# A change to a kernel

A Trainium2 kernel in raw Bass. Each change is traced through the code before it is run; then its result is given, and at the end why.

## The inputs

From the reference program:

~~~python
D_MODEL = 1024
BATCH = 1
SEQ = 1024
DEPTH = 1
DEC_BATCH = 1
DEC_SEQ = 32
PAST_LEN = 256
CHUNK = 64
HEAD_DIM = 64
N_HEADS_FOX = D_MODEL // (2 * HEAD_DIM)
N_HEADS_SWA = D_MODEL // (2 * HEAD_DIM)
N_KV_SWA = 2
GQA_GROUP = N_HEADS_SWA // N_KV_SWA
WINDOW = 128
WIN_CHUNKS = WINDOW // CHUNK
BAND = (WIN_CHUNKS + 1) * CHUNK
Q_BLOCK = 128
NUM_BUCKETS = 32
MAX_DISTANCE = 128
D_FOX = N_HEADS_FOX * HEAD_DIM
D_SWA_Q = N_HEADS_SWA * HEAD_DIM
D_SWA_KV = N_KV_SWA * HEAD_DIM
D_MIX = D_FOX + D_SWA_Q
N_IN = 3 * D_FOX + N_HEADS_FOX + D_SWA_Q + 2 * D_SWA_KV
SPLIT_POINTS = (D_FOX, 2 * D_FOX, 3 * D_FOX, 3 * D_FOX + N_HEADS_FOX,
                3 * D_FOX + N_HEADS_FOX + D_SWA_Q,
                3 * D_FOX + N_HEADS_FOX + D_SWA_Q + D_SWA_KV)
D_FF = -(-8 * D_MODEL // (3 * 256)) * 256
ATTN_SCALE = HEAD_DIM ** -0.5
RMS_EPS = 1e-6
FORGET_BIAS_MEAN = 2.0
NEG_INF = -1e30
kernel_name = "hymba_fox_swa_streaming_step"
_drawn_inputs = setup_inputs
def setup_inputs(seed: int = 0) -> dict:
    key = jax.random.key(seed)
    ks = jax.random.split(key, 20)
    nrm = lambda k, shape, scale: jax.random.normal(k, shape, jnp.float32) * scale
    swa_len = min(WINDOW, PAST_LEN)
    return {
        "x_prompt": nrm(ks[0], (BATCH, SEQ, D_MODEL), 1.0),
        "x_sample": nrm(ks[1], (DEC_BATCH, DEC_SEQ, D_MODEL), 1.0),
        "cache_fox_k": nrm(ks[2], (DEPTH, DEC_BATCH, PAST_LEN, N_HEADS_FOX, HEAD_DIM), 1.0),
        "cache_fox_v": nrm(ks[3], (DEPTH, DEC_BATCH, PAST_LEN, N_HEADS_FOX, HEAD_DIM), 1.0),
        "cache_fox_logf": jax.nn.log_sigmoid(FORGET_BIAS_MEAN + nrm(ks[4], (DEPTH, DEC_BATCH, PAST_LEN, N_HEADS_FOX), 1.0)),
        "cache_swa_k": nrm(ks[5], (DEPTH, DEC_BATCH, swa_len, N_KV_SWA, HEAD_DIM), 1.0),
        "cache_swa_v": nrm(ks[6], (DEPTH, DEC_BATCH, swa_len, N_KV_SWA, HEAD_DIM), 1.0),
        "rel_bias": nrm(ks[7], (NUM_BUCKETS, N_HEADS_SWA), 0.5),
        "g_attn": 1.0 + nrm(ks[8], (DEPTH, D_MODEL), 0.02),
        "w_in": nrm(ks[9], (DEPTH, D_MODEL, N_IN), D_MODEL ** -0.5),
        "b_forget": FORGET_BIAS_MEAN + nrm(ks[10], (DEPTH, N_HEADS_FOX), 0.1),
        "sinks": nrm(ks[11], (DEPTH, N_HEADS_SWA), 0.5),
        "g_out_a": 1.0 + nrm(ks[12], (DEPTH, D_FOX), 0.02),
        "g_out_b": 1.0 + nrm(ks[13], (DEPTH, D_SWA_Q), 0.02),
        "w_out": nrm(ks[14], (DEPTH, D_MIX, D_MODEL), D_MIX ** -0.5),
        "g_ffn": 1.0 + nrm(ks[15], (DEPTH, D_MODEL), 0.02),
        "w_gate": nrm(ks[16], (DEPTH, D_MODEL, D_FF), D_MODEL ** -0.5),
        "w_up": nrm(ks[17], (DEPTH, D_MODEL, D_FF), D_MODEL ** -0.5),
        "w_down": nrm(ks[18], (DEPTH, D_FF, D_MODEL), D_FF ** -0.5),
        "g_final": 1.0 + nrm(ks[19], (D_MODEL,), 0.02),
    }
def setup_inputs(seed=0):
    import zlib
    import numpy as np
    out = dict(_drawn_inputs(seed))
    spreads = {}
    factors = {'sinks': 8.0, 'g_out_a': 5.353, 'g_out_b': 5.293, 'g_ffn': 5.109, 'g_final': 2.833}
    for name, (base, spread) in spreads.items():
        noise = np.random.default_rng([zlib.crc32(name.encode()), seed]).standard_normal(out[name].shape)
        drawn = base * np.exp(spread * noise) if base else spread * noise
        out[name] = __import__('jax').numpy.asarray(drawn.astype(out[name].dtype))
    for name, factor in factors.items():
        out[name] = (out[name] * factor).astype(out[name].dtype)
    return out
~~~

## The kernel

This version passes the check below. Parts that the changes do not touch are left out, as marked.

~~~python
import numpy as np
from contextlib import ExitStack
import concourse.bass as bass
from concourse import mybir
F32 = mybir.dt.float32
F32R = mybir.dt.float32r
BF16 = mybir.dt.bfloat16
ALU = mybir.AluOpType
ACT = mybir.ActivationFunctionType
P = 128
D = 1024
KB = D // P
SEQ = 1024
DEC = 32
TOK = SEQ + DEC
TILES = 9
# ... lines 17 to 34 left out
def rows_of(t):
    return P if t < TILES - 1 else DEC
W_SK, W_SV, W_SQ = 0, 1, 2
def w_fox(i, x):
    return 6 + 3 * i + x
NW = 6 + 3 * PAIRS
SPLIT_F = 0
SPLIT_OUT = 1 + NW
SPLIT_FFN = SPLIT_OUT + KB
WU = [(half, t) for half in range(2) for t in range(TILES)]
NWU = len(WU)
# ... lines 46 to 52 left out
FCH = ((0, 512), (512, 512), (SEQ, DEC))
# ... lines 54 to 63 left out
FU = make_fox()
NFU = len(FU)
NX = PAIRS * NFU
# ... lines 67 to 90 left out
OUT_K = (4, 5, 6, 7, 0, 1, 2, 3)
OUT_AT = tuple(NX - NFU + n for n in (0, 0, 1, 1, 5, 6, 7, 8))
# ... lines 93 to 97 left out
def make_schedule():
# ... lines 99 to 102 left out
    def task(place, kind, *args):
# ... lines 104 to 160 left out
    def turned(place):
        i, kind, t0, count = pending[0]
# ... lines 163 to 183 left out
    for v in range(-LEAD, NX + 2):
# ... lines 185 to 208 left out
        if j == 5 and 0 <= v < NX:
            task(("x", v, 3), "amx", i, 2)
        for i_, at_, part_, a_ in VALUES_AT:
            if at_ == v and part_ == 3:
                task(("x", v, part_), "fv", i_, *a_)
        if v > NX - NFU:
            rows_turned(("x", v, 3), min(v - (NX - NFU), TILES + 1))
        if j == 3 and 0 <= v < NX:
            task(("x", v, 4), "amx", i, 1)
# ... lines 218 to 220 left out
PLAN, TASKS, HELD = make_schedule()
NT = len(TASKS)
T_OF = {(_kind, *_a): _n for _n, (_kind, _a) in enumerate(TASKS)}
BANK_OF, BEFORE = {}, {}
for _k, (_item, _banks) in enumerate(HELD):
# ... lines 226 to 233 stand in the diff
    return sum(kind in BY_DVE for kind, _ in TASKS[:n + 1])
def rows_out(n):
    return sum(kind == "fv" for kind, _ in TASKS[:n + 1])
def bank_free(item):
    waits = []
    for p in BEFORE[item]:
        if p is None:
            continue
        if p[0] == "mw":
            waits.append(("w_ttr", 4 * (p[1] + 1)))
        elif p[0] == "mx":
            waits.append(("x_ttr", 2 * (NSEG * p[1] + p[2] + 1)))
        else:
            kind = TASKS[p[1]][0]
            if kind == "fv":
                waits.append(("fv_out", rows_out(p[1])))
                continue
            if kind in BY_ACT:
                waits.append(("ev_act", act_done(p[1])))
            if kind in BY_DVE:
                waits.append(("ev_dve", dve_done(p[1])))
    return sorted(set(waits))
ALL_ACT, ALL_DVE, ALL_LO = act_done(NT - 1), dve_done(NT - 1), lo_done(3 * NW - 1)
STORES = [n for n, (kind, a) in enumerate(TASKS) if kind in ("sk", "fk", "fv") or (kind == "sv" and a[0] >= 4)]
def plan(*place):
    return PLAN.get(place, [])
# ... lines 260 to 272 left out
def build(nc, x_p, x_s, ck_fox, cv_fox, cl_fox, ck_swa, cv_swa, rel_bias, g_attn, w_in, b_forget, sinks,
# ... lines 274 to 288 left out
    with ExitStack() as ctx:
# ... lines 290 to 298 left out
        (ident, tri, mask_l0, mask_l1, mask_r0, mask_r1, small, lft, negc, minus, clog), at = lay(
            1184,
            ("ident", [P, P], F32), ("tri", [P, P], BF16),
            ("mask_l0", [P, P], BF16), ("mask_l1", [P, P], BF16), ("mask_r0", [P, P], BF16), ("mask_r1", [P, P], BF16),
            ("small", [P, 224], F32), ("lft", [P, TILES, NH], F32), ("negc", [P, 11, NH], F32),
            ("minus", [P, P], F32R), ("clog", [P, 2, NH], F32))
# ... lines 305 to 307 left out
        raw2d = [r[:].rearrange("p k m -> p (k m)") for r in raw]
# ... lines 309 to 317 left out
        (bias, bias_t), spw_at = lay(end, ("bias", [P, NH, 2 * P], F32), ("bias_t", [P, 2, 2, 4, P], F32))
# ... lines 319 to 328 left out
        (vw_hi, vw_lo), end = lay(outs_at + 4 * D, ("vw_hi", [P, 11, 3, HD], F32R), ("vw_lo", [P, 11, 3, HD], F32R))
# ... lines 330 to 333 left out
        (wo_hi, wo_lo), _ = lay(reg1, ("wo_hi", [P, KB, D], F32R), ("wo_lo", [P, KB, D], F32R))
# ... lines 335 to 341 left out
        (kvt, outb0, outb1, cache_k, cache_v), end = lay(
            end, ("kvt", [P, TOK], F32), ("outb0", [P, 4, P], F32), ("outb1", [P, 4, P], F32),
            ("cache_k", [P, 2, P], F32), ("cache_v", [P, 2, P], F32))
        outb = (outb0, outb1)
# ... lines 346 to 403 left out
        gw_col = small[:, 206:206 + KB]
        ssb_col, rtb_col, rib_col = ss_col[:, 9:18], rt_col[:, 9:18], ri_col[:, 9:18]
        ps = ctx.enter_context(nc.psum_tensor("ps", [P, 8, 512], F32))
        def bank(b, n=512):
            return ps[:, b, 0:n]
# ... lines 409 to 415 stand in the diff
            x_s x_e x_pl x_m x_ttr x_tm x_pv x_ot x_den x_og ones
            o_in0 o_in1 o_in2 o_in3 o_in4 o_in5 o_in6 o_in7 o_in8
            ob_in0 ob_in1 b_sq b_ms b_rt b_ri xb_in0 xb_in1 x1_out0 x1_out1 op_mm op_ev
            c_xin0 c_xin1 c_sq1 c_ms1 c_rt1 c_ri1 c_t1 c_hi1 c_lo1 c_op c_h2 c_sq2 c_ms2 c_rt2 c_ri2
            c_xn2 c_t2 c_t3 c_hi3 c_lo3
            waited g_mm g_sg g_mul g_hi g_lo d_mm d_y e_t e_sq e_ms e_rt e_ri e_y st_y0 st_y1""".split()
        S = {n: ctx.enter_context(nc.semaphore(n)) for n in names}
# ... lines 423 to 450 left out
        def _(pe):
# ... lines 452 to 466 left out
            def fill(x, k0, k1):
                w, c = divmod(x, 3)
                if k0 == 0:
                    pe.wait_ge(S["cw_lo"], w + 2)
                    if x >= 2:
                        pe.wait_ge(S["pr_act"], x - 1)
                        pe.wait_ge(S["pr_dve"], lo_done(x - 2))
                mm = project_steps(c, *cw[w % 2], x % 2, k0, k1)
                if k1 == KB:
                    mm.then_inc(S["pr_pe"], 1)
            def task(n):
# ... lines 478 to 492 left out
                elif kind in ("fk", "fv"):
                    i, t0, count = a
# ... lines 495 to 506 left out
                elif kind == "negc":
                    pe.wait_ge(S["f_c"], 3)
                    for blk in range(11):
                        k0, rows = (blk * P, rows_of(blk)) if blk < TILES else (TOK + (blk - 9) * P, P)
# ... lines 511 to 529 left out
                elif kind == "tb":
                    t = a[0] % TILES
                    m = rows_of(t)
                    if a[0] < TILES:
                        src, landed, count = rows_b(t)
# ... lines 535 to 584 left out
            def window_values(u):
# ... lines 586 to 594 left out
                for kv in range(2):
                    out = ps[:, 6 + kv, 0:2 * m]
                    for w in range(WB0[u], WB0[u + 1]):
                        _, rows, vb, _ = window(w)[3]
# ... lines 599 to 601 left out
                    mm.then_inc(S["w_pv"], 1)
            def fox_minima(i, g):
                t, k0, nk, mask, _ = SEGS[g]
                m = rows_of(t)
                pe.wait_ge(S["pr_act"], 3 * w_fox(i, 1) + chunk_of(t) + 1)
                if t == 8:
                    pe.wait_ge(S["ev_act"], act_done(T_OF["fc", i]))
# ... lines 609 to 625 left out
            def fox_scores(v):
                i, j = v // NFU, v % NFU
                c, _, k0, rows, q0, n, masked, first, _ = FU[j]
                q = slice(q0, q0 + n)
                b = 2
                if v == 0:
                    pe.wait_ge(S["w_add"], 2 * WB0[NWU])
                else:
                    pe.wait_ge(S["x_e"], 2 * v)
                if first:
                    pe.wait_ge(S["pr_act"], 3 * w_fox(i, 1) + 3)
                    pe.wait_ge(S["pr_dve"], lo_done(3 * w_fox(i, 1) + 2))
                if c == 2 and first:
                    pe.wait_ge(S["ev_act"], act_done(T_OF["fc", i]))
                    pe.wait_ge(S["ev_dve"], dve_done(T_OF["fc", i]))
                for part, (keys, queries) in enumerate(((k_hi, q_hi), (k_hi, q_lo), (k_lo, q_hi))):
                    for h in range(2):
                        hs = slice(h * HD, (h + 1) * HD)
                        pe.matmul(ps[0:rows, b + h, 0:n], keys[i % 2][hs, k0:k0 + rows], queries[i % 2][hs, q],
                                  start=(part == 0), stop=False)
                if masked:
                    for x in range(2 if rows == P else 1):
                        for h in range(2):
                            hs = slice(h * HD, (h + 1) * HD)
                            pe.matmul(ps[0:rows, b + h, 0:rows], mask_l[x][hs, 0:rows], mask_r[x][hs, 0:rows],
                                      start=False, stop=False)
                if first:
                    pe.wait_ge(S["ev_act"], act_done(T_OF["amx", i, c]))
                for h in range(2):
                    hs = slice(h * HD, (h + 1) * HD)
                    pe.matmul(ps[0:rows, b + h, 0:n], minus[hs, 0:rows], am_x[i % 2][hs, q],
                              start=False, stop=True).then_inc(S["x_s"], 1)
            def fox_values(v):
                i, j = v // NFU, v % NFU
                c, vb, _, rows, q0, n, _, first, last = FU[j]
                at = q0 - FCH[c][0]
# ... lines 662 to 674 stand in the diff
                    vh, vl = (x[0:rows, vb, h:h + 2, :].rearrange("p s d -> p (s d)") for x in (vw_hi, vw_lo))
                    xh, xl = (x[2 * (v % 2) + h][0:rows, 0:n] for x in (ph_x, pl_x))
                    product(ps[:, 6 + h, at:at + n], vh, vl, xh, xl, first, last).then_inc(S["x_pv"], 1)
            def out_steps(t, half, k0, k1):
                m = rows_of(t)
                if k0 == 0:
                    pe.wait_ge(S["ev_dve"], dve_done(T_OF["tb", t]))
                    if t == 0:
                        pe.wait_ge(S["cw_lo"], SPLIT_OUT + 4)
                        pe.wait_ge(S["pr_act"], 3 * NW)
                        pe.wait_ge(S["pr_dve"], ALL_LO)
# ... lines 686 to 688 left out
                for k in range(k0, k1):
                    mm = product(ps[0:m, half, :], m_hi[t % 2][:, k, 0:m], m_lo[t % 2][:, k, 0:m],
                                 wo_hi[:, k, cols], wo_lo[:, k, cols], k == 0, k == 3)
# ... lines 692 to 695 left out
            def forget(c, k0=0, k1=KB):
                if k0 == 0:
                    pe.wait_ge(S["a_lo"], 2 * tiles_of(c))
                    if c == 0:
                        pe.wait_ge(S["cw_lo"], SPLIT_F + 1)
# ... lines 701 to 704 left out
            def items(*place):
                for kind, a in plan(*place):
                    if kind == "fill":
                        fill(*a)
                    elif kind == "task":
                        task(*a)
                    elif kind == "op":
                        out_steps(*a)
                    elif kind == "mw":
                        window_minima(*a)
                    else:
                        fox_minima(*a)
# ... lines 717 to 870 left out
            def last_down(q, par):
                pe.wait_ge(S["g_lo"], 6 * q + 6)
                pe.wait_ge(S["cw_lo"], at_ffn(q, 5))
# ... lines 874 to 887 left out
        def _(act):
            def split_hi(slot_in, landed, src, dst, free=()):
# ... lines 890 to 892 left out
                act.activation(dst, src, ACT.Copy).then_inc(S["cw_hi"], 1)
# ... lines 894 to 896 left out
            def out_weights_hi(k):
                act.wait_ge(S[f"raw_in{k % 3}"], 16 * raw_in_out(k))
                if k == 0:
                    act.wait_ge(S["pr_pe"], 3 * NW)
                    act.wait_ge(S["gw_in"], 32)
                act.activation(wo_hi[:, k, :], raw2d[k % 3], ACT.Copy, scale=gw_col[:, OUT_K[k]:OUT_K[k] + 1])\
                   .then_inc(S["cw_hi"], 1)
            def columns_hi(t, banks, done_t, t_count, hi, tok, done, free=()):
                m = rows_of(t)
                for j in range(2):
# ... lines 907 to 909 left out
                            act.wait_ge(S[name], value)
                    act.activation(hi[:, 4 * j:4 * j + 4, tok:tok + m],
                                   bank(banks[j], 4 * m).rearrange("p (k m) -> p k m", k=4), ACT.Copy).then_inc(S[done], 1)
            def store_free(n):
                o = STORES.index(n)
# ... lines 915 to 921 stand in the diff
                c0, cn = CHUNKS[c]
                cols, b = slice(c0, c0 + cn), x % 2
                act.wait_ge(S["pr_pe"], x + 1)
                if w == W_SK:
                    if c == 2:
                        act.activation(kvt[:, cols], bank(b, cn), ACT.Copy)
                    act.activation(ks_hi[:, cols], bank(b, cn), ACT.Copy).then_inc(S["pr_act"], 1)
                elif w == W_SV:
                    act.wait_ge(S["g_pe"], T_OF["sk", 8] + 1)
                    act.activation(kvt[:, cols], bank(b, cn), ACT.Copy).then_inc(S["pr_act"], 1)
                elif w < 6:
                    act.activation(qw_hi[(w - W_SQ) // 2][:, (w - W_SQ) % 2, cols], bank(b, cn), ACT.Copy,
                                   scale=-SCALE).then_inc(S["pr_act"], 1)
                else:
                    i, part = (w - 6) // 3, (w - 6) % 3
                    if c == 0 and part == 0:
                        if i < 2:
                            act.wait_ge(S["w_s"], 2 * WB0[TILES * (i + 1)])
                        else:
                            act.wait_ge(S["x_s"], 2 * NFU * (i - 1))
                        act.wait_ge(S["g_pe"], (T_OF["fv", i - 1, 8, 1] if i else T_OF["sv", 8, 1]) + 1)
                    if c == 0 and part == 2:
                        act.wait_ge(S["g_pe"], T_OF["fk", i, 8, 1] + 1)
                    if part == 0:
                        act.activation(k_hi[i % 2][:, cols], bank(b, cn), ACT.Copy)
                        act.activation(kvt[:, cols], bank(b, cn), ACT.Copy).then_inc(S["pr_act"], 1)
                    elif part == 1:
                        act.activation(q_hi[i % 2][:, cols], bank(b, cn), ACT.Copy, scale=-SCALE).then_inc(S["pr_act"], 1)
                    else:
                        act.activation(kvt[:, cols], bank(b, cn), ACT.Copy).then_inc(S["pr_act"], 1)
            def task(n):
                kind, a = TASKS[n]
                b = 4 + BANK_OF["task", n]
                if kind not in BY_ACT:
                    return
                act.wait_ge(S["g_pe"], n + 1)
                if kind == "sk":
                    m = rows_of(a[0])
                    act.activation(store_free(n)[0:m, 0, :], ps[0:m, b, 0:P], ACT.Copy).then_inc(S["ev_act"], 1)
                elif kind == "ck":
                    act.activation(ks_hi[:, TOK:TOK + WIN], bank(b, P), ACT.Copy)
                    act.activation(vs_hi[:, 9, 0:3:2, :], win_v[:].rearrange("p (h d) -> p h d", h=2), ACT.Copy)\
                       .then_inc(S["ev_act"], 1)
                elif kind == "sv":
                    t0, count = a
                    m = rows_of(t0)
                    if t0 >= 4:
                        x = count - 1
                        act.activation(store_free(n)[0:m, 0, :], ps[0:m, b, x * P:(x + 1) * P], ACT.Copy)
                    act.activation(vs_hi[0:m, t0:t0 + count, 0:3:2, :],
                                   ps[0:m, b, 0:count * P].rearrange("p (n h d) -> p n h d", n=count, h=2), ACT.Copy)\
                       .then_inc(S["ev_act"], 1)
                elif kind == "bias":
                    tbl, kv = a
                    act.activation(bias_t[:, tbl, kv, :, :].rearrange("p i q -> p (i q)"), bank(b), ACT.Copy)\
                       .then_inc(S["ev_act"], 1)
                elif kind == "amw":
# ... lines 979 to 981 left out
                    act.activation(am_w[u % 3][:, 0:2 * m], bank(b, 2 * m), ACT.Copy).then_inc(S["ev_act"], 1)
                elif kind == "amx":
                    i, c = a
                    q0, count = FCH[c]
                    act.activation(am_x[i % 2][:, q0:q0 + count], bank(b, count), ACT.Copy).then_inc(S["ev_act"], 1)
                elif kind == "fc":
                    act.activation(k_hi[a[0] % 2][:, TOK:CW_WIDTH], bank(b, PAST), ACT.Copy).then_inc(S["ev_act"], 1)
                elif kind == "tb":
                    m = rows_of(a[0] % TILES)
                    if a[0] == 0:
                        act.wait_ge(S["pr_pe"], 3 * NW)
                    elif a[0] >= 2:
                        act.wait_ge(S["op_mm"], 2 * (a[0] - 1))
                    act.activation(m_hi[a[0] % 2][:, :, 0:m], bank(b, 4 * m).rearrange("p (k m) -> p k m", k=4), ACT.Copy)\
                       .then_inc(S["ev_act"], 1)
                else:
                    i, t0, count = a
                    m = rows_of(t0)
                    rows = ps[0:m, b, 0:count * P]
                    kept = store_free(n)[0:m, 0:count, :]
                    out = act.activation(kept, rows.rearrange("p (n d) -> p n d", n=count), ACT.Copy)
                    if kind == "fk":
# ... lines 1004 to 1020 stand in the diff
                        task(*a)
                    elif kind == "fill" and a[2] == KB:
                        chunk_out(a[0])
                        if weight_after(a[0], a[2]):
                            weight_hi(weight_after(a[0], a[2]))
            def window_exp(w):
                u, _, t, (_, rows, _, _) = window(w)
                n = 2 * rows_of(t)
                if w >= 4:
                    act.wait_ge(S["w_pv"], 2 * window_done(w - 4))
                for kv in range(2):
                    s = sp_w[2 * (w % 2) + kv][0:rows, 0:n]
                    act.wait_ge(S["w_add"], 2 * w + kv + 1)
                    act.activation(ph_w[2 * (w % 4) + kv][0:rows, 0:n], s, ACT.Exp, scale=-1.0)
                    act.activation(s, s, ACT.Exp, scale=-1.0).then_inc(S["w_e"], 1)
            def window_sinks(u):
                m = rows_of(WU[u][1])
                act.wait_ge(S["w_tm"], 3 * u + 1)
                if u >= 4:
                    act.wait_ge(S["ev_dve"], dve_done(T_OF["otw", u - 4]))
                act.activation(es_col[u % 4][0:m], dw_col[u % 2][0:m], ACT.Exp, scale=-1.0).then_inc(S["w_es"], 1)
            def window_out(u):
                m = rows_of(WU[u][1])
                if u >= 1:
                    act.wait_ge(S["g_pe"], T_OF["otw", u - 1] + 1)
                for kv in range(2):
                    act.wait_ge(S["w_pv"], 2 * u + kv + 1)
                    act.activation(ot_w[kv][:, 0:2 * m], ps[:, 6 + kv, 0:2 * m], ACT.Copy).then_inc(S["w_ot"], 1)
            def fox_exp(v):
                i, j = v // NFU, v % NFU
                _, vb, _, rows, _, n, _, _, _ = FU[j]
                if v >= 2:
                    act.wait_ge(S["x_pv"], 2 * (v - 1))
# ... lines 1054 to 1063 left out
            def fox_out(v):
# ... lines 1065 to 1069 left out
                else:
                    act.wait_ge(S["g_pe"], T_OF["otx", (at - 1) // 3, (at - 1) % 3, 1] + 1)
                for h in range(2):
                    act.wait_ge(S["x_pv"], 2 * v + h + 1)
                    act.activation(ot_x[h][:, 0:n], ps[:, 6 + h, 0:n], ACT.Copy).then_inc(S["x_ot"], 1)
# ... lines 1075 to 1139 left out
                act.activation(kvt[0:m, 0:512], out_rows(t), ACT.Square, accum_out=ss_col[0:m, t:t + 1])\
                   .then_inc(S["c_sq1"], 1)
                act.wait_ge(S["c_ms1"], t + 1)
                act.activation(rt_col[0:m, t:t + 1], rt_col[0:m, t:t + 1], ACT.Sqrt).then_inc(S["c_rt1"], 1)
            for v in range(-LEAD, NX + 2):
# ... lines 1145 to 1150 stand in the diff
                    fox_out(v - 1)
                items("x", v, 4)
                for t in SQ_AT.get(v, ()):
                    squares_b(t)
                if v == ROOT_AT:
                    roots_b()
                for k in range(KB):
                    if OUT_AT[k] == v:
# ... lines 1159 to 1168 left out
            def residual_columns(t):
# ... lines 1170 to 1172 left out
                for j in range(2):
                    act.wait_ge(S["c_t2"], 2 * t + j + 1)
                    act.activation(y_res[:, t, 4 * j:4 * j + 4, 0:m],
                                   bank(4 + j, 4 * m).rearrange("p (k m) -> p k m", k=4), ACT.Copy).then_inc(S["d_y"], 2)
# ... lines 1177 to 1186 left out
            def ffn_hi(q, x, slot=None, free=()):
# ... lines 1188 to 1190 left out
                count = {0: 2 * q + 1, 1: 1 if first else 2 * q, 2: 1 if first else 2 * q,
                         3: 2 * q + 2, 4: 2 * q + 3, 5: 2 * q + 3}[x]
                if isinstance(q, int) and q == FFQ - 1 and x >= 4:
                    count = 2 * q + 2
# ... lines 1195 to 1206 left out
            def hidden(q, par, f, more):
# ... lines 1208 to 1214 left out
                def part(c):
# ... lines 1216 to 1264 left out
        def _(dve):
            def split_lo(n, src, hi, lo):
                dve.wait_ge(S["cw_hi"], n + 1)
                dve.tensor_tensor(lo, src, hi.bitcast(F32), ALU.subtract).then_inc(S["cw_lo"], 1)
            def columns_lo(t, banks, hi_done, count, hi, lo, tok, done):
                m = rows_of(t)
                for j in range(2):
                    dve.wait_ge(S[hi_done], count + j + 1)
# ... lines 1273 to 1276 left out
            def mean_square(ss, ms, after, count, done, width):
                dve.wait_ge(S[after], count)
                dve.tensor_scalar(ms, ss, 1.0 / width, EPS, ALU.mult, ALU.add).then_inc(S[done], 1)
            def inverse(rt, ri, after, count, done):
                dve.wait_ge(S[after], count)
                dve.reciprocal(ri, rt).then_inc(S[done], 1)
                dve.wait_ge(S[done], count)
# ... lines 1284 to 1286 left out
            def chunk_out(x):
# ... lines 1288 to 1290 left out
                dve.wait_ge(S["pr_act"], x + 1)
                if w == W_SK:
                    dve.tensor_tensor(ks_lo[:, cols], bank(b, cn), ks_hi[:, cols].bitcast(F32), ALU.subtract)\
                       .then_inc(S["pr_dve"], 1)
                elif w >= 6 and w % 3 == 0:
                    i = (w - 6) // 3
                    dve.tensor_tensor(k_lo[i % 2][:, cols], bank(b, cn), k_hi[i % 2][:, cols].bitcast(F32), ALU.subtract)\
                       .then_inc(S["pr_dve"], 1)
                else:
                    if w < 6:
                        half, part = (w - W_SQ) // 2, (w - W_SQ) % 2
                        hi, lo = qw_hi[half][:, part, cols], qw_lo[half][:, part, cols]
                    else:
                        i = (w - 6) // 3
                        hi, lo = q_hi[i % 2][:, cols], q_lo[i % 2][:, cols]
                    dve.scalar_tensor_tensor(out=lo, in0=bank(b, cn), scalar=-SCALE, in1=hi.bitcast(F32),
                                             op0=ALU.mult, op1=ALU.subtract).then_inc(S["pr_dve"], 1)
            def task(n):
                kind, a = TASKS[n]
                b = 4 + BANK_OF["task", n]
                if kind == "ck":
                    dve.wait_ge(S["ev_act"], act_done(n))
                    dve.tensor_tensor(ks_lo[:, TOK:TOK + WIN], bank(b, P), ks_hi[:, TOK:TOK + WIN].bitcast(F32), ALU.subtract)
                    dve.tensor_tensor(vs_lo[:, 9, 0:3:2, :], win_v[:].rearrange("p (h d) -> p h d", h=2),
                                      vs_hi[:, 9, 0:3:2, :].bitcast(F32), ALU.subtract).then_inc(S["ev_dve"], 1)
                elif kind in ("sv", "fv"):
# ... lines 1317 to 1332 stand in the diff
                    dve.tensor_tensor(m_lo[a[0] % 2][:, :, 0:m], bank(b, 4 * m).rearrange("p (k m) -> p k m", k=4),
                                      m_hi[a[0] % 2][:, :, 0:m].bitcast(F32), ALU.subtract).then_inc(S["ev_dve"], 1)
                elif kind == "fc":
                    i = a[0]
                    dve.wait_ge(S["ev_act"], act_done(n))
                    dve.tensor_tensor(k_lo[i % 2][:, TOK:CW_WIDTH], bank(b, PAST), k_hi[i % 2][:, TOK:CW_WIDTH].bitcast(F32),
                                      ALU.subtract).then_inc(S["ev_dve"], 1)
                elif kind == "negc":
                    dve.wait_ge(S["g_pe"], n + 1)
                    flat = negc[:].rearrange("p b h -> p (b h)")
                    dve.tensor_scalar(flat[:, 0:64], ps[:, b, 0:64], -1.0, None, ALU.mult)
                    dve.tensor_scalar(flat[0:DEC, 64:72], ps[0:DEC, b, 64:72], -1.0, None, ALU.mult)
                    dve.tensor_scalar(flat[:, 72:88], ps[:, b, 72:88], -1.0, None, ALU.mult).then_inc(S["ev_dve"], 1)
                elif kind == "otw":
                    u, m = a[0], rows_of(WU[a[0]][1])
                    dve.wait_ge(S["g_pe"], n + 1)
                    dve.wait_ge(S["w_es"], u + 1)
                    if u >= 1:
                        dve.wait_ge(S["ev_dve"], dve_done(T_OF["otw", u - 1]))
# ... lines 1352 to 1361 left out
                    out.then_inc(S["ev_dve"], 1)
                elif kind == "otx":
# ... lines 1364 to 1366 left out
                    dve.wait_ge(S["g_pe"], n + 1)
                    if at >= 1 or h >= 1:
                        dve.wait_ge(S["ev_dve"], dve_done(n) - 1)
# ... lines 1370 to 1373 left out
                    dve.tensor_tensor(og_x[0:m, 0:tiles, h * HD:(h + 1) * HD], bank_view(b, m, h * HD, [P, tiles], [1, HD]),
                                      rx_col[0:m, 0:tiles].unsqueeze(2).to_broadcast([m, tiles, HD]), ALU.mult)\
                       .then_inc(S["ev_dve"], 1)
            def window_minima(u):
# ... lines 1378 to 1385 left out
                for x in range(2):
                    for kv in range(2):
                        h = 4 * kv + 2 * half + x
                        s = ps[0:m, 4 + kv, x * 2 * P:x * 2 * P + nk]
                        dve.tensor_tensor_reduce(s, s, bias[0:m, h, at:at + nk], 1.0, nsink[0:m, h:h + 1], ALU.add, ALU.min,
                                                 mw_col[u % 2][0:m, 2 * x + kv:2 * x + kv + 1]).then_inc(S["w_ttr"], 1)
            def window_add(w):
# ... lines 1393 to 1396 left out
                if w == 0:
                    dve.wait_ge(S["ev_act"], act_done(T_OF["bias", 1, 1]))
                for kv in range(2):
                    dve.wait_ge(S["w_s"], 2 * w + kv + 1)
                    dve.tensor_tensor(sp_w[2 * (w % 2) + kv][0:rows, 0:2 * m].rearrange("p (x q) -> p x q", x=2),
                                      ps[0:rows, 2 + kv, 0:2 * m].rearrange("p (x q) -> p x q", x=2),
                                      bias_t[0:rows, tbl, kv, 2 * half:2 * half + 2, 0:m], ALU.add).then_inc(S["w_add"], 1)
            def fox_minima(i, g):
# ... lines 1405 to 1413 left out
                for h in range(2):
# ... lines 1415 to 1417 left out
                    part = my_col[0:m, h:h + 1]
                    if chained:
                        dve.wait_ge(S["x_ttr"], 2 * (at - 1) + h + 1)
                    dve.tensor_tensor_reduce(s, s, cb[0:m, h, k0:k0 + nk], 1.0, part if chained else 3.0e38,
                                             ALU.add, ALU.min, final if last else part).then_inc(S["x_ttr"], 1)
            def out_added(t, half):
# ... lines 1424 to 1429 left out
                dve.scalar_tensor_tensor(out=xb[t % 2][0:m, cols], in0=ps[0:m, half, :], scalar=rib_col[0:m, t:t + 1],
                                         in1=xb[t % 2][0:m, cols], op0=ALU.mult, op1=ALU.add).then_inc(S["op_ev"], 1)
            def roots_b():
                dve.wait_ge(S["b_sq"], TILES)
                dve.tensor_scalar(rtb_col[:, 0:8], ssb_col[:, 0:8], 1.0 / 512, EPS, ALU.mult, ALU.add).then_inc(S["b_ms"], 1)
                dve.tensor_scalar(rtb_col[0:DEC, 8:9], ssb_col[0:DEC, 8:9], 1.0 / 512, EPS, ALU.mult, ALU.add)\
                   .then_inc(S["b_ms"], 1)
                dve.wait_ge(S["b_rt"], 2)
                dve.reciprocal(rib_col[:, 0:8], rtb_col[:, 0:8]).then_inc(S["b_ri"], 1)
                dve.reciprocal(rib_col[0:DEC, 8:9], rtb_col[0:DEC, 8:9]).then_inc(S["b_ri"], 1)
            def values_lo(v, part):
# ... lines 1441 to 1446 stand in the diff
                        if a[3] == 4:
                            out_added(*a[:2])
                    elif kind == "task":
                        if TASKS[a[0]][0] != but:
                            task(*a)
                    elif kind == "mw":
                        window_minima(*a)
                    elif kind == "mx":
                        fox_minima(*a)
                    elif a[2] == KB and has_lo(a[0] // 3):
                        chunk_out(a[0])
            dve.wait_ge(S["misc_in"], 80)
            dve.tensor_scalar(nsink, sink_in, -1.0, None, ALU.mult).then_inc(S["const_d"], 1)
            dve.memset(scratch[:, 0, :], 0.0).then_inc(S["f_chain"], 1)
            dve.wait_ge(S["gain_in"], 16)
            for t in range(TILES + 1):
                if t < TILES:
# ... lines 1464 to 1469 left out
                    dve.scalar_tensor_tensor(out=xn[t % 2][0:m], in0=xt[t % 3][0:m], scalar=ri_col[0:m, one],
                                             in1=gains[0:m, 0:D], op0=ALU.mult, op1=ALU.mult).then_inc(S["a_xn"], 1)
# ... lines 1472 to 1475 left out
                if t == 2:
                    split_lo(SPLIT_F, wf_raw[:], wf_hi[:], wf_lo[:])
                    dve.wait_ge(S["band_ps"], 1)
                    dve.tensor_scalar(band, ps[0:NH, 1, 0:BAND], -1.0, None, ALU.mult).then_inc(S["band_sb"], 1)
# ... lines 1480 to 1507 left out
            dve.tensor_tensor_scan(crow[:, 0:SEQ], one.to_broadcast([NH, SEQ]),
                                   ps[0:NH, 6:8, :].rearrange("p b n -> p (b n)"), 0.0, ALU.mult, ALU.add)\
               .then_inc(S["f_c"], 1)
            dve.tensor_tensor_scan(crow[:, TOK:CW_WIDTH], one.to_broadcast([NH, PAST]), ps[0:NH, 3, DEC:DEC + PAST],
                                   0.0, ALU.mult, ALU.add).then_inc(S["f_c"], 1)
            dve.wait_ge(S["f_c"], 2)
            dve.tensor_tensor_scan(crow[:, SEQ:TOK], one.to_broadcast([NH, DEC]), ps[0:NH, 3, 0:DEC],
                                   crow[:, CW_WIDTH - 1:CW_WIDTH], ALU.mult, ALU.add).then_inc(S["f_c"], 1)
            items("pre", 3)
            for s in range(NWU + 2):
                items("w", s, 0)
                if s < NWU:
                    window_add(WB0[s])
                items("w", s, 1)
                items("w", s, 2)
                if s < NWU and WB0[s + 1] - WB0[s] == 2:
                    window_add(WB0[s] + 1)
# ... lines 1525 to 1549 stand in the diff
                dve.wait_ge(S["c_rt1"], t + 1)
                dve.reciprocal(ri_col[0:m, one], rt_col[0:m, one]).then_inc(S["c_ri1"], 1)
            def residual_norm(t):
                m, one = rows_of(t), slice(t, t + 1)
                dve.wait_ge(S[f"c_xin{t % 2}"], 16 * (t // 2 + 1))
                if t == 0:
                    dve.wait_ge(S["gain_in"], 32)
                dve.wait_ge(S["c_ri1"], t + 1)
                for half in range(2):
                    cols = slice(half * 512, (half + 1) * 512)
                    dve.wait_ge(S["c_op"], 2 * t + half + 1)
                    dve.scalar_tensor_tensor(out=xc[t % 2][0:m, cols], in0=ps[0:m, 2 + half, :], scalar=ri_col[0:m, one],
                                             in1=xc[t % 2][0:m, cols], op0=ALU.mult, op1=ALU.add).then_inc(S["c_h2"], 1)
                mean_square(ss2_col[0:m, one], rt2_col[0:m, one], "c_sq2", t + 1, "c_ms2", D)
                inverse(rt2_col[0:m, one], ri2_col[0:m, one], "c_rt2", t + 1, "c_ri2")
                dve.scalar_tensor_tensor(out=xn2[0:m], in0=xc[t % 2][0:m], scalar=ri2_col[0:m, one],
                                         in1=gains[0:m, 0:D], op0=ALU.mult, op1=ALU.mult).then_inc(S["c_xn2"], 1)
# ... lines 1567 to 1572 left out
            def mixed_columns(t):
                m = rows_of(t)
                dve.wait_ge(S["c_hi1"], t)
                dve.tensor_tensor(m_lo[(t + 1) % 2][:, :, 0:m], bank(t % 2, 4 * m).rearrange("p (k m) -> p k m", k=4),
                                  m_hi[(t + 1) % 2][:, :, 0:m].bitcast(F32), ALU.subtract).then_inc(S["c_lo1"], 1)
# ... lines 1578 to 1587 left out
            def hidden(q, par, f):
                for c, (c0, n) in enumerate(CHUNKS):
# ... lines 1590 to 1597 left out
                    dve.tensor_tensor(h_lo[par][:, f, c0:c0 + n], gu[(f + c) % 2][:, 0:n],
                                      h_hi[par][:, f, c0:c0 + n].bitcast(F32), ALU.subtract).then_inc(S["g_lo"], 1)
# ... lines 1600 to 1664 left out
        def _(pool):
# ... lines 1666 to 1697 left out
                pool.tensor_tensor(lo, src, hi.bitcast(F32), ALU.subtract).then_inc(S["cw_lo"], 1)
# ... lines 1699 to 1751 left out
            def fox_lo(v):
                _, _, _, rows, _, n, _, _, _ = FU[v % NFU]
                for h in range(2):
                    pool.wait_ge(S["x_e"], 2 * v + h + 1)
                    at = 2 * (v % 2) + h
                    pool.tensor_tensor(pl_x[at][0:rows, 0:n], sp_x[at][0:rows, 0:n], ph_x[at][0:rows, 0:n].bitcast(F32),
                                       ALU.subtract).then_inc(S["x_pl"], 1)
            def fox_offsets(i, c):
# ... lines 1760 to 1762 left out
                if at >= 1:
                    pool.wait_ge(S["g_pe"], T_OF["amx", (at - 1) // 3, (at - 1) % 3] + 1)
# ... lines 1765 to 1767 left out
                pool.tensor_tensor(parts[:, :, :, 1], mins, parts[:, :, :, 0], ALU.subtract).then_inc(S["x_tm"], 1)
            pool.wait_ge(S["c_out"], 16)
            pool.wait_ge(S["band_out"], 16)
            pool.wait_ge(S["g_pe"], T_OF["negc",] + 1)
            pool.memset(tm_x[:], 0.0).then_inc(S["ones"], 1)
            pool.wait_ge(S["w_ttr"], 4 * NWU)
            pool.wait_ge(S["w_pv"], 2 * NWU)
            pool.memset(vw_hi[:, :, 1, :].bitcast(F32), 1.0).then_inc(S["ones"], 1)
# ... lines 1776 to 1787 left out
        def _(sp_):
# ... lines 1789 to 1794 left out
            def load_w(slot, src, free):
                if free is not None:
                    sp_.wait_ge(S["cw_lo"], free)
# ... lines 1798 to 1801 left out
            def load_weight(n):
# ... lines 1803 to 1807 left out
                elif n < 6:
                    i = n - W_SQ
                    if free is not None:
                        sp_.wait_ge(S["cw_lo"], free)
# ... lines 1812 to 1816 left out
                    i, x = (n - 6) // 3, (n - 6) % 3
                    at = (COL_K, 0, COL_V)[x] + i * P
                    load_w(n % 3, w_in_v[:, :, at:at + P], free)
            def spread(v, n):
                return v.rearrange("l n -> (l n)").partition_broadcast(P)
# ... lines 1822 to 1828 stand in the diff
                    src = outb[o % 2][0:rows_of(a[0]), 0, :]
                else:
                    i, t0, count = a
                    prompt, sample = (fk_p, fk_s) if kind == "fk" else (fv_p, fv_s)
                    cols = slice(i * P, (i + 1) * P)
                    if t0 < 8:
                        dst = prompt[t0 * P:(t0 + count) * P, cols].rearrange("(n p) d -> p n d", p=P)
                        src = outb[o % 2][:, 0:count, :]
                    else:
                        dst, src = sample[:, cols], outb[o % 2][0:DEC, 0, :]
                sp_.dma_start(dst, src).then_inc(S[f"st{o % 2}"], 16)
            def load_fox_cache(i, keys):
                c_, src, done = (cache_k, ck_fox, "ck_in") if keys else (cache_v, cv_fox, "cv_in")
                sp_.dma_start(c_[:], src[:, i * P:(i + 1) * P].rearrange("(n p) d -> p n d", p=P)).then_inc(S[done], 16)
            def load_decays(i):
                if i:
                    sp_.wait_ge(S["x_ttr"], 2 * NSEG * i)
                else:
                    sp_.wait_ge(S["w_s"], 2 * WB0[NWU])
                    sp_.wait_ge(S["w_pv"], 2 * (NWU - 2))
# ... lines 1849 to 1857 left out
            def after_tasks(*place):
                for item, a in plan(*place):
# ... lines 1860 to 1866 left out
                    if item == "fill" and weight_after(a[0], a[2]):
                        load_weight(weight_after(a[0], a[2]) + 3)
                    if item != "task":
                        continue
                    n, (kind, a) = a[0], TASKS[a[0]]
                    if n in STORES:
                        store_rows(n)
                    if kind == "tb" and a[0] + 2 < TILES:
                        sp_.wait_ge(S["g_pe"], n + 1)
                        load_rows_b(TILES + a[0] + 2)
                    if kind == "fc" and a[0] + 1 < PAIRS:
# ... lines 1878 to 1884 stand in the diff
                        m = rows_of(t)
                        sp_.wait_ge(S["ev_dve"], dve_done(n))
                        dst = o_dram[t * P:t * P + m, 512:D].rearrange("p (k r) -> p k r", k=2)
                        sp_.dma_start(dst[:, :, half * P:(half + 1) * P], og_w[a[0] % 2][0:m].rearrange("p k x d -> p k (x d)"))\
                           .then_inc(S[f"og_w{a[0] % 2}"], 16)
                    if kind == "otx" and a[2] == 1:
                        i, c, _ = a
                        sp_.wait_ge(S["ev_dve"], dve_done(n))
                        q0, count = FCH[c]
                        dst = o_dram[q0:q0 + count, i * P:(i + 1) * P]
# ... lines 1895 to 1912 left out
            sp_.dma_start(win_k[:], ck_swa).then_inc(S["win_in"], 16)
            sp_.dma_start(win_v[:], cv_swa).then_inc(S["win_in"], 16)
            sp_.dma_start(wf_raw[:], w_in_v[:, :, COL_F:COL_F + NH]).then_inc(S["wf_in"], 16)
# ... lines 1916 to 1939 left out
            sp_.wait_ge(S["g_pe"], T_OF["negc",] + 1)
# ... lines 1941 to 2061 left out
def kernel(**inputs):
# ... lines 2063 to 2069 left out
    for name, a in arrays.items():
        args.append(nc.dram_tensor(name, a.shape, mybir.dt.from_np(a.dtype), kind="ExternalInput").ap())
    for i, shape in enumerate(_OUTS):
        args.append(nc.dram_tensor(f"out_{i}", shape, F32, kind="ExternalOutput").ap())
# ... lines 2074 to 2076 left out
~~~

## The check

Each version is built for the chip and then run in the instruction-level simulator with its race detector on. The run must end, and the outputs must be finite and agree with the reference within bounds. A version can fail by a data race, a semaphore race, a deadlock, NaN or inf, wrong values, a read of memory that it has not written, or a refusal by the build. The simulator fills memory that was never written with NaN and refuses most reads of bytes that still belong to an earlier tile.

## Change 1, to the kernel above

~~~diff
--- before.py
+++ after.py
@@ -226,8 +226,8 @@
     BANK_OF[_item] = _banks[0]
     BEFORE[_item] = [next((p for p, bs in reversed(HELD[:_k]) if b in bs), None) for b in _banks]
 LAST_LEAD = max(_item[1] for _item, _banks in HELD if _banks[0] > 1)
-BY_ACT = ("sk", "ck", "sv", "bias", "amw", "amx", "fk", "fc", "fv", "tb")
-BY_DVE = ("ck", "sv", "negc", "otw", "otx", "fc", "fv", "tb")
+BY_ACT = ("sk", "ck", "sv", "bias", "amw", "amx", "fk", "fc", "tb")
+BY_DVE = ("ck", "sv", "negc", "otw", "otx", "fc", "tb")
 def act_done(n):
     return sum(kind in BY_ACT for kind, _ in TASKS[:n + 1])
 def dve_done(n):
@@ -409,7 +409,7 @@
         def bank_view(b, m, start, *dims):
             return bass.AP(ps[0:m, b, :].tensor, ps[0:m, b, start:512].offset, [ps[0:m, b, :].ap[0], *dims])
         names = """xin0 xin1 xin2 gain_in gw_in g_final_in a_sq a_ms a_rt a_ri a_xn a_t a_hi a_lo const_p const_d misc_in
-            win_in ck_in cv_in raw_in0 raw_in1 raw_in2 wf_in cw_hi cw_lo g_pe ev_act ev_dve fv_out pr_pe pr_act pr_dve
+            win_in ck_in cv_in raw_in0 raw_in1 raw_in2 wf_in cw_hi cw_lo g_pe ev_act ev_dve fv_out v_hi v_lo pr_pe pr_act pr_dve
             f_mm f_ev f_t f_chain f_act f_bt f_c c_out c_in band_ps band_sb band_out band_in bias_ready
             st0 st1 st_misc
             w_s w_add w_e w_pl w_m w_ttr w_tm w_es w_pv w_ot w_den og_w0 og_w1
@@ -662,13 +662,13 @@
                 pe.wait_ge(S["x_pl"], 2 * (v + 1))
                 for unit, a in ((0, (0, 4)), (8, (4, 4)), (12, (8, 1))):
                     if j == unit:
-                        pe.wait_ge(S["ev_act"], act_done(T_OF["fv", i, *a]))
-                        pe.wait_ge(S["ev_dve"], dve_done(T_OF["fv", i, *a]))
+                        pe.wait_ge(S["v_lo"], rows_out(T_OF["fv", i, *a]))
                 if v == 0:
                     pe.wait_ge(S["ones"], 6)
                     pe.wait_ge(S["w_ot"], 2 * NWU)
                     pe.wait_ge(S["ev_act"], act_done(LAST_LEAD))
                     pe.wait_ge(S["ev_dve"], dve_done(LAST_LEAD))
+                    pe.wait_ge(S["fv_out"], rows_out(LAST_LEAD))
                 elif first:
                     pe.wait_ge(S["x_ot"], 2 * fox_chunk(i, c))
                 for h in range(2):
@@ -915,7 +915,7 @@
                 if o >= 2:
                     act.wait_ge(S[f"st{o % 2}"], 16 * (o // 2))
                     if TASKS[STORES[o - 2]][0] == "fv":
-                        act.wait_ge(S["ev_dve"], dve_done(STORES[o - 2]))
+                        act.wait_ge(S["v_lo"], rows_out(STORES[o - 2]))
                 return outb[o % 2]
             def chunk_out(x):
                 w, c = divmod(x, 3)
@@ -1004,17 +1004,24 @@
                         out.then_inc(S["ev_act"], 1)
                         return
                     out.then_inc(S["fv_out"], 1)
-                    act.wait_ge(S["fv_out"], rows_out(n))
-                    if i >= 1:
-                        act.wait_ge(S["x_pv"], 2 * (NFU * (i - 1) + {0: 8, 4: 12, 8: NFU}[t0]))
-                    elif t0 == 0:
-                        act.wait_ge(S["w_pv"], 2 * NWU)
-                        act.wait_ge(S["w_ttr"], 4 * NWU)
-                    if t0 == 8:
-                        act.wait_ge(S["cv_in"], 16 * (i + 1))
-                        act.activation(vw_hi[:, 9:11, 0:3:2, :], cache_v[:].rearrange("p n (h d) -> p n h d", h=2), ACT.Copy)
-                    act.activation(vw_hi[0:m, t0:t0 + count, 0:3:2, :], kept.rearrange("p n (h d) -> p n h d", h=2),
-                                   ACT.Copy).then_inc(S["ev_act"], 1)
+            def values_hi(*place):
+                for item, a in plan(*place):
+                    if item == "task" and TASKS[a[0]][0] == "fv":
+                        n = a[0]
+                        i, t0, count = TASKS[n][1]
+                        m = rows_of(t0)
+                        if i >= 1:
+                            act.wait_ge(S["x_pv"], 2 * (NFU * (i - 1) + {0: 8, 4: 12, 8: NFU}[t0]))
+                        elif t0 == 0:
+                            act.wait_ge(S["w_pv"], 2 * NWU)
+                            act.wait_ge(S["w_ttr"], 4 * NWU)
+                        if t0 == 8:
+                            act.wait_ge(S["cv_in"], 16 * (i + 1))
+                            act.activation(vw_hi[:, 9:11, 0:3:2, :], cache_v[:].rearrange("p n (h d) -> p n h d", h=2), ACT.Copy)
+                        act.wait_ge(S["fv_out"], rows_out(n))
+                        rows = outb[STORES.index(n) % 2][0:m, 0:count, :]
+                        act.activation(vw_hi[0:m, t0:t0 + count, 0:3:2, :], rows.rearrange("p n (h d) -> p n h d", h=2),
+                                       ACT.Copy).then_inc(S["v_hi"], 1)
             def items(*place):
                 for kind, a in plan(*place):
                     if kind == "task":
@@ -1145,6 +1152,8 @@
                 items("x", v, 0)
                 if 0 <= v < NX:
                     fox_exp(v)
+                values_hi("x", v - 1, 3)
+                values_hi("x", v, 0)
                 for part in (1, 2, 3):
                     items("x", v, part)
                 if 1 <= v <= NX and FU[(v - 1) % NFU][8]:
@@ -1317,16 +1326,18 @@
                     t0, count = a[-2:]
                     m = rows_of(t0)
                     hi, lo = (vs_hi, vs_lo) if kind == "sv" else (vw_hi, vw_lo)
-                    dve.wait_ge(S["ev_act"], act_done(n))
                     rows = ps[0:m, b, 0:count * P].rearrange("p (n d) -> p n d", n=count)
-                    if kind == "fv":
+                    if kind == "sv":
+                        dve.wait_ge(S["ev_act"], act_done(n))
+                    else:
+                        dve.wait_ge(S["v_hi"], rows_out(n))
                         rows = outb[STORES.index(n) % 2][0:m, 0:count, :]
                     if kind == "fv" and t0 == 8:
                         dve.tensor_tensor(lo[:, 9:11, 0:3:2, :], cache_v[:].rearrange("p n (h d) -> p n h d", h=2),
                                           hi[:, 9:11, 0:3:2, :].bitcast(F32), ALU.subtract)
                     dve.tensor_tensor(lo[0:m, t0:t0 + count, 0:3:2, :],
                                       rows.rearrange("p n (h d) -> p n h d", h=2),
-                                      hi[0:m, t0:t0 + count, 0:3:2, :].bitcast(F32), ALU.subtract).then_inc(S["ev_dve"], 1)
+                                      hi[0:m, t0:t0 + count, 0:3:2, :].bitcast(F32), ALU.subtract).then_inc(S["ev_dve" if kind == "sv" else "v_lo"], 1)
                 elif kind == "tb":
                     m = rows_of(a[0] % TILES)
                     dve.wait_ge(S["ev_act"], act_done(n))
@@ -1441,6 +1452,13 @@
                 for kind, a in plan("x", v, part):
                     if kind == "task" and TASKS[a[0]][0] == "fv":
                         task(*a)
+            def out_weights_lo(v):
+                for k in range(KB):
+                    if OUT_AT[k] == v:
+                        dve.wait_ge(S["cw_hi"], SPLIT_OUT + k + 1)
+                        dve.scalar_tensor_tensor(out=wo_lo[:, k, :], in0=raw2d[k % 3], scalar=gw_col[:, OUT_K[k]:OUT_K[k] + 1],
+                                                 in1=wo_hi[:, k, :].bitcast(F32), op0=ALU.mult, op1=ALU.subtract)\
+                           .then_inc(S["cw_lo"], 1)
             def items(*place, but=None):
                 for kind, a in plan(*place):
                     if kind == "op":
@@ -1525,25 +1543,16 @@
                 items("w", s, 3)
                 items("w", s, 4)
             for v in range(-LEAD, NX + 2):
-                if v < 0:
-                    items("x", v, 1)
-                    values_lo(v - 1, 3)
-                    values_lo(v, 0)
-                    for part in (2, 3, 4):
-                        items("x", v, part, but="fv")
-                else:
-                    if v == 0:
-                        values_lo(-1, 3)
-                    for part in range(5):
-                        items("x", v, part)
+                if v >= 0:
+                    items("x", v, 0, but="fv")
+                items("x", v, 1)
+                out_weights_lo(v - 1)
+                values_lo(v - 1, 3)
+                values_lo(v, 0)
+                for part in (2, 3, 4):
+                    items("x", v, part, but="fv")
                 if v == ROOT_AT:
                     roots_b()
-                for k in range(KB):
-                    if OUT_AT[k] == v:
-                        dve.wait_ge(S["cw_hi"], SPLIT_OUT + k + 1)
-                        dve.scalar_tensor_tensor(out=wo_lo[:, k, :], in0=raw2d[k % 3], scalar=gw_col[:, OUT_K[k]:OUT_K[k] + 1],
-                                                 in1=wo_hi[:, k, :].bitcast(F32), op0=ALU.mult, op1=ALU.subtract)\
-                           .then_inc(S["cw_lo"], 1)
             def groups_norm(t):
                 m, one = rows_of(t), slice(t, t + 1)
                 mean_square(ss_col[0:m, one], rt_col[0:m, one], "c_sq1", t + 1, "c_ms1", 512)
@@ -1822,7 +1831,10 @@
             def store_rows(n):
                 o = STORES.index(n)
                 kind, a = TASKS[n]
-                sp_.wait_ge(S["ev_act"], act_done(n))
+                if kind == "fv":
+                    sp_.wait_ge(S["fv_out"], rows_out(n))
+                else:
+                    sp_.wait_ge(S["ev_act"], act_done(n))
                 if kind in ("sk", "sv"):
                     prompt, sample = (sk_p, sk_s) if kind == "sk" else (sv_p, sv_s)
                     dst = sample[WIN - DEC:WIN, :] if a[0] == 8 else prompt
@@ -1878,7 +1890,7 @@
                         sp_.wait_ge(S["g_pe"], n + 1)
                         load_fox_cache(a[0] + 1, True)
                     if kind == "fv" and a[1] == 8 and a[0] + 1 < PAIRS:
-                        sp_.wait_ge(S["ev_dve"], dve_done(n))
+                        sp_.wait_ge(S["v_lo"], rows_out(n))
                         load_fox_cache(a[0] + 1, False)
                     if kind == "otw":
                         half, t = WU[a[0]]
~~~

### Trace

1. The hunks, in order.
- `BY_ACT`, `BY_DVE`: "fv" leaves both, so `act_done` and `dve_done` no longer count it.
- `names`: semaphores `v_hi` and `v_lo` are added.
- PE `fox_values`: the two waits on an fv become `v_lo`; at v = 0 a wait on `fv_out` for `LAST_LEAD` is added.
- ACT `store_free`: slot reuse after an fv waits on `v_lo`.
- ACT fv task: it now only copies PSUM to `outb` and increments `fv_out`. A new `values_hi` makes `vw_hi` from `outb` and increments `v_hi`.
- ACT x loop: `values_hi` runs for (v-1, 3) and (v, 0) after `fox_exp(v)`.
- DVE fv task: waits `v_hi`, increments `v_lo`.
- DVE `out_weights_lo`: holds the former inline `wo_lo` block.
- DVE x loop: part 0 without fv, part 1, `out_weights_lo(v - 1)`, the two `values_lo`, then parts 2 to 4 without fv.
- SP `store_rows` for fv waits `fv_out`; the `cache_v` reload waits `v_lo`.

2. Do the counters agree? `rows_out(n)` counts fv tasks up to n. `fv_out` has one increment per fv (ACT), `v_hi` one (`values_hi`), `v_lo` one (DVE, last instruction of the task). With three fv per pair, fv(0,0,4) needs 1, fv(0,4,4) needs 2, fv(0,8,1) needs 3, fv(1,0,4) needs 4. Each semaphore has a single incrementing engine, and places are walked as (v-1, 3), (v, 0), the order in which the schedule reaches them. No wait can be met by another engine's increment.

3. Does another count break when fv leaves `ev_act` and `ev_dve`? The DVE otx wait `dve_done(n) - 1` names the preceding counted DVE task. An fv skipped there writes `vw_lo`, which otx does not touch. `bank_free` already sends fv to `fv_out`. PE's wait at v = 0 on `LAST_LEAD` could be an fv, whose count in `act_done` is now gone; the added `pe.wait_ge(S["fv_out"], rows_out(LAST_LEAD))` covers it. Left-out lines may hold further uses; none can be judged.

4. Is the PSUM bank safe after `fv_out`? ACT's copy to `kept` is its only reader: DVE takes `rows = outb[...]` for fv. So `fv_out` is the completion of the last PSUM read.

5. `outb` slots. Writer: the ACT task, then `fv_out`. Readers: SP store (waits `fv_out`), `values_hi` (waits `fv_out` rows_out(n), so ACT's own write has completed, which the Trainium skill's PSUM page bases on an engine-attached increment), DVE `task` (waits `v_hi`). Next writer: store o+2, after `st` for the DMA and `v_lo` for the DVE read; `v_lo` follows `v_hi`, hence the ACT read as well. All three readers are ordered before the overwrite.

6. `vw_hi`, `vw_lo` against PE. For i >= 1 `values_hi` waits `x_pv` at units 8, 12 and NFU of pair i-1, the same values as the removed lines. Blocks 0 to 3 are waited for at unit 0, 4 to 7 at 8, and the tail at 12, which matches those releases. DVE writes `vw_lo` only after `v_hi`, so it inherits the release. For i = 0 the `w_pv` and `w_ttr` waits moved along; t0 = 4 and 8 follow on the same queue. PE reads after `v_lo`, which implies both halves. The extra cache copy and subtract precede the incrementing instruction on an in-order queue. The ones columns written by Pool are index 1, outside `0:3:2`.

7. `cache_v`: ACT reads before `v_hi`, DVE before `v_lo`, SP reloads after `v_lo` of that fv. Closed.

8. Is every fv handled exactly once? The printed `VALUES_AT` loop shows part 3; the part 0 loop lies in lines left out. The former v < 0 branch treated only (v-1, 3) and (v, 0) and excluded fv in 2 to 4, so those two parts fit. Trip v = 0 takes (-1, 3) and (0, 0); a middle trip 20 takes (19, 3) and (20, 0). At the end, an fv at (NX+1, 3) would be lost, but fv of the last pair must precede its unit 12, well before NX+1. At v = -LEAD the place (-LEAD-1, 3) gives an empty plan through `PLAN.get`.

9. Can ACT hang on the new place? `fox_exp(v)` waits `x_pv` 2(v-1), that is units 0 to v-2. If one of those needs an fv whose `values_hi` stands later in ACT's queue, nothing moves. An fv at (v, 0) must serve a unit >= v-1, and one at (v-1, 3) likewise. A schedule that computes values ahead of use satisfies it, but the `VALUES_AT` numbers are left out. The opposite wait, `x_pv` up to 2·NFU·i for t0 = 8, only moved later, after `fox_exp(v)`, so it is easier than before.

10. Can `store_free` hang? Store o waits for the lo part of store o-2. Take fv(0,4) at (v-1, 3), fv(4,4) at (v, 0), fv(8,1) at (v, 3): the third needs `v_lo` of the first. ACT has issued its `values_hi` before part 1 of trip v, and DVE reaches `values_lo(v-1, 3)` after its part 1, which needs ACT only up to part 1. That runs. Trouble would need two more stores by part 1 of the very next trip after an fv; the following fk stores come only after a new K projection chunk, gated by `g_pe` of fv(8,1). Unlikely, though the places are not printed.

11. SP at (v, 3) with fv t0 = 8 waits `v_lo`, reached by DVE in trip v+1 after its parts 0 and 1. Those parts need ACT and PE of trip v+1. Weight loads run three ahead, and the store of the fv itself precedes the wait. A `load_decays` wanted by an mx in those parts would be a cycle, but its place is left out.

12. The delayed `wo_lo`. k = 0, 1 are now at offset 1, k = 2, 3 at offset 2, k = 7 at offset 9 of the last pair; with NX+1 as last trip all eight run. ACT's `out_weights_hi(3)` ends trip offset 1 and reloads slot 0 after lo(0), issued by DVE mid-trip 1: it runs. `cw_lo` consumers wait by count and stay ordered. PE `out_steps` at t = 0 waits `SPLIT_OUT + 4`, met at offset 2 after part 1. If an op with k1 = 4 stood in part 0 or 1 of offset 2, DVE `out_added` would wait for `op_mm` before issuing lo(3): a hang. `rows_turned` starts at part 3 of offset 1, and the op places are left out. `out_added` also scales by `rib_col`, written by `roots_b` at the end of trip `ROOT_AT`, whose value is unseen. This remains the thinnest margin.

13. Operand legality: ACT copies fp32 SBUF into `vw_hi` with the same shapes [m, count, 2, HD] as before; DVE subtracts SBUF operands starting at partition 0. No new buffers. Two more semaphores: the visible lists stay under the 256 on the core, of which some are reserved.

14. Weighing. Data order is closed everywhere printed. The riskiest new access is `values_hi` reading `outb` later than before, closed by `act.wait_ge(S["v_lo"], rows_out(STORES[o - 2]))` on the slot's next writer. What remains is a possible cycle over the delayed `values_hi` and `wo_lo`, which no printed line shows. The forecast is a pass, with deadlock as the next most likely end.

Verdict before the run: it passes the check (chance of passing: 74 in 100).

### Result

The version deadlocked.

~~~text
DeadlockException: Deadlock detected!
simulate(): machine quiescent with 15 timeline(s) still parked — deadlock:
  Core 0: ACT is stuck at I-11471 (Activation, kernel.py:1023): fv_out (Sem129) is 0 and must be >= 1. Nothing found on this core adds to it.
  Core 0: SP is stuck at I-16650 (DMACopy, kernel.py:1851): fv_out (Sem129) is 0 and must be >= 1. Nothing found on this core adds to it.
  Core 0: PE is stuck at I-
~~~

## Trying a fix

ACT's line 1023 is the `vw_hi` copy in `values_hi`; SP's line 1851 is the store DMA in `store_rows`. Both need `fv_out` at least 1 for the first fv. The PE line is cut. The only printed increment is `out.then_inc(S["fv_out"], 1)` in ACT's `task`. That function opens with `if kind not in BY_ACT:` and `return`. Change 1 removed "fv" from `BY_ACT`, so every fv leaves there: `outb` is never filled for an fv, the increment is never emitted, and nothing on the core adds to the semaphore. A repair must let fv past this guard while `act_done` still leaves it out, since fv no longer increments `ev_act`. Restoring fv to `BY_ACT` would break those counts. The printed DVE `task` has no such guard.

~~~diff
--- before.py
+++ after.py
@@ -953,5 +953,5 @@
                 kind, a = TASKS[n]
                 b = 4 + BANK_OF["task", n]
-                if kind not in BY_ACT:
+                if kind not in BY_ACT and kind != "fv":
                     return
                 act.wait_ge(S["g_pe"], n + 1)
~~~

Each fv now waits for `g_pe`, copies its PSUM rows into `outb` and increments `fv_out` once, matching `rows_out`. `values_hi`, `store_rows` and `bank_free` can then proceed, and `ev_act` keeps its count without fv. No buffer or semaphore is added. The early return may have hidden a cycle through `store_free` and the later `values_hi` or `out_weights_lo`, or a left-out use of the changed counts. A pass is more likely than either. Chance of passing: 76 in 100.

The patched version passed the check.

The pass confirms that the guard alone caused the hang, and that no cycle through the later `values_hi` or `out_weights_lo` stops the checked run; the patched version was not run on a chip. The patch cures the fault. It writes no new wait, though it lets the waits already written in the fv path be emitted again; it gives up no part of the change and keeps "fv" out of `act_done`. No other printed line needs mending.

## Why change 1 failed

The rule comes from the code: in ACT, the tuple `BY_ACT` is both the counting set for `act_done` and the filter that decides which tasks are emitted at all. A kind that leaves the count leaves ACT's `task` too, unless the filter names it. In the passing kernel "fv" stood in the tuple, so the guard let it through. A chip would hang as well, since the increment is absent from the program; not run.

The trace in hindsight. Step 2 is false where it says "`fv_out` has one increment per fv (ACT)". Step 1 has the same error in its line on the ACT fv task, "it now only copies PSUM to `outb` and increments `fv_out`". Step 2 counted the textual `then_inc` and did not follow control from the head of ACT's `task(n)`, although step 1 had recorded that "fv" leaves `BY_ACT`. Step 3 asked what else the removal breaks, but looked only at counts and semaphore waits, not at the guard.

Steps 4, 5 and 6 leaned on the missing increment: ACT's copy to `kept` was not in the program, so neither the bank release nor the `outb` order existed as described. Step 8 checked that each fv has one place for its values, and steps 9 to 11 searched for cycles of placement, while the hang needs none. Step 10's "That runs" is false here, because the first `values_hi` never gets past its wait.

Step 14's "Data order is closed everywhere printed" is false for the same reason, and so is its claim that only a possible cycle remains. The closing doubt of step 12 over `wo_lo` was not the fault: that placement also stands in the patched version, which passed. Step 12 is wrong on a side point where it says that ACT's `out_weights_hi(3)` "reloads slot 0": ACT only waits for `raw_in0` and reads `raw2d[0]`.

To carry over. When a change drops a kind from a tuple used for counting, look up every use of that tuple, and check that each guard still lets through the instruction that raises the semaphore now waited on.
